# A change to a kernel

A Trainium2 kernel in raw Bass. Each change is traced through the code before it is run; then its result is given, and at the end why.

## The inputs

From the reference program:

~~~python
D_MODEL = 1024
BATCH = 1
SEQ = 1024
DEPTH = 1
CHUNK = 64
Q_BLOCK = 128
EPS = 1e-6
N_BRANCHES = 4
BRANCH_WIDTH = D_MODEL // 4
HEADS = 4
HEAD_DIM = BRANCH_WIDTH // HEADS
D_FF = 4 * D_MODEL
DN_DK = HEAD_DIM
DN_DV = HEAD_DIM
CONV_K = 4
MLA_NOPE = HEAD_DIM
MLA_ROPE = HEAD_DIM // 2
MLA_V = HEAD_DIM
MLA_Q_LORA = D_MODEL // 4
MLA_KV_LORA = D_MODEL // 8
ROPE_THETA = 10000.0
GLA_DK = HEAD_DIM // 2
GLA_DV = HEAD_DIM
GLA_RANK = 16
GLA_TAU = 16.0
FOX_DH = HEAD_DIM
IN_SIZES = (
    HEADS * (2 * DN_DK + DN_DV), HEADS * DN_DV, HEADS, HEADS,
    MLA_Q_LORA, MLA_KV_LORA, MLA_ROPE,
    HEADS * GLA_DK, HEADS * GLA_DK, HEADS * GLA_DV, HEADS * GLA_DV, GLA_RANK,
    HEADS * FOX_DH, HEADS * FOX_DH, HEADS * FOX_DH, HEADS,
)
IN_WIDTH = sum(IN_SIZES)
CTX_LEN = 256
GRID_W = 64
N_MIXERS = 4
BRANCH_W = D_MODEL // 2
MIX_W = N_MIXERS * BRANCH_W
HEAD_DIM_2 = 64
N_HEADS_A = BRANCH_W // HEAD_DIM_2
A_CONV = 4
RG_C = 8.0
B_CONV = 3
C_CONV = 31
N_IN_SLOTS = 11
def setup_inputs(seed=0):
    out = dict(first_inputs(seed))
    for name, value in second_inputs(seed + 1).items():
        if name != "x":
            out[name + "_2"] = value
    return out
def setup_inputs(seed=0):
    import zlib
    import numpy as np
    out = dict(_drawn_inputs(seed))
    spreads = {}
    factors = {'mla_q_norm': 5.526,
     'mla_kv_norm': 3.896,
     'ctx_2': 46.04,
     'mod_b_2': 3.359,
     'norm_g_2': 4.476,
     'a_br_2': 59.477,
     'a_bi_2': 42.465,
     'c_ln_g_2': 174.918,
     'c_ln_b_2': 200.0,
     'c_pw_b_2': 200.0,
     'd_b_2': 37.552,
     'd_scale_2': 8.0,
     'gla_gate_bias': 5.248,
     'c_ctx_2': 8.0}
    for name, (base, spread) in spreads.items():
        noise = np.random.default_rng([zlib.crc32(name.encode()), seed]).standard_normal(out[name].shape)
        drawn = base * np.exp(spread * noise) if base else spread * noise
        out[name] = jnp.asarray(drawn.astype(out[name].dtype))
    for name, factor in factors.items():
        out[name] = (out[name] * factor).astype(out[name].dtype)
    return out
~~~

## The kernel

This version passes the check below. Parts that the changes do not touch are left out, as marked.

~~~python
from contextlib import ExitStack
import numpy as np
import concourse.bass as bass
from concourse import mybir
F32 = mybir.dt.float32
F32R = mybir.dt.float32r
ALU = mybir.AluOpType
ACT = mybir.ActivationFunctionType
AX_X = mybir.AxisListType.X
P = 128
S = 1024
D = 1024
KT = D // P
HALF = 512
NH = S // HALF
BLK = S // P
HEADS, DH = 4, 64
CH = 64
GDK = 32
ROPE = 32
# ... lines 21 to 23 left out
GRID_W = 64
WINDOWS = (2, 4, 8, 16)
WK = 8
class Steps:
    def __init__(self, c, engine, spec):
        self.c, self.engine, self.sem, self.base = c, engine, c.steps[engine], c.base[engine]
        self.at, self.count, self.order, n = {}, {}, [], 0
        for item in spec:
            what, k = item if isinstance(item, tuple) else (item, 1)
            turns = (what,) if isinstance(what, str) else what
            for m, name in enumerate(turns):
                assert name not in self.at, name
                self.at[name], self.count[name] = (n + m + 1, len(turns)), k
            self.order += list(turns) * k
            n += k * len(turns)
        self.n, self.next = n, 0
    def place(self, name, k=None):
        k = self.count[name] - 1 if k is None else k
        assert 0 <= k < self.count[name], (name, k)
        return self.at[name][0] + k * self.at[name][1]
    def value(self, name, k=None, i=0):
        return i * self.n + (self.base + self.place(name, k))
    def value_before(self, name, i, k=None):
        assert self.base >= self.n
        return i * self.n + (self.base - self.n + self.place(name, k))
    def step(self, name):
        assert self.order[self.next] == name, (self.engine, self.order[self.next], name)
        self.next = (self.next + 1) % self.n
        return self.sem
    def end(self, iterations=1):
        assert self.next == 0, (self.engine, self.order[self.next])
        self.c.base[self.engine] = self.base + iterations * self.n
# ... lines 56 to 71 left out
        self.psum = ctx.enter_context(nc.psum_tensor("psum", [P, 8, HALF], F32))
# ... lines 73 to 88 left out
def gemm(nc, c, weights, n_units, kt, rhs, act_per_unit=0, act_epilogue=None,
         dve_per_unit=0, dve_epilogue=None, banks_read_by="act", first=0, unroll=2,
         extra_kt=0, extra_rhs=None, halves=NH, cols=HALF, then=None, background=None, pool_cuts=False,
         banks_free=None, rhs_by_unit=False, lead=None, lead_order=None):
# ... lines 93 to 125 left out
            def load(u, s, turn, q, fresh, j):
                if not fresh:
                    sp.wait_ge(c.low_ready, u + (u0 - 1))
                if not (fresh and ready):
                    sp.dma_start(c.raw[:, s, 0:w], weights[u + first]).then_inc(c.loaded[s], 16)
                if "sp" in background:
                    background["sp"](sp, q, j)
# ... lines 133 to 272 left out
    def begin(self, n, hidden, bank, then=None):
# ... lines 274 to 277 left out
        self.n, self.hidden, self.bank, self.following = n, hidden, bank, then
# ... lines 279 to 299 left out
    def pe(self, eng, upto):
        self._run("pe", self.pe_program, eng, upto - 1)
# ... lines 302 to 400 left out
    def end(self):
        assert self.planned == PORTIONS * self.n, self.planned
        for name, (program, at) in self.programs.items():
            assert at is None, (name, at)
        assert len(self.programs) == 4
# ... lines 406 to 421 left out
def vec(c, name, k=0, n=1):
# ... lines 423 to 425 left out
def bcast(ap, n):
    return ap.unsqueeze(2).broadcast_to([ap.shape[0], ap.shape[1], n])
def over_heads(ap, n=HEADS):
    return ap.unsqueeze(1).broadcast_to([ap.shape[0], n, ap.shape[1]])
def heads(ap, n=HEADS):
    return ap.rearrange("p (h m) -> p h m", h=n)
# ... lines 432 to 445 left out
    dma, vecs = Steps(c, "dma", [("load", 48)]), Steps(c, "vec", [("eps", 2)])
# ... lines 447 to 461 left out
def norm_input(nc, c, t, hidden):
    with ExitStack() as ctx:
# ... lines 464 to 471 left out
        vecs = Steps(c, "vec", ["rstd", ("scaled", half), "rstd_1", ("scaled_1", half),
                                ("low", KT * NH)])
        pes = Steps(c, "pe", [("turned", KT * NH)])
# ... lines 475 to 479 left out
        with nc.Block() as block:
# ... lines 481 to 507 left out
                    a.wait_ge(pes.sem, pes.value("turned", g))
# ... lines 509 to 515 left out
            def _(v):
# ... lines 517 to 525 left out
                for g in range(KT * NH):
                    h, k = g // KT, g % KT
                    v.wait_ge(act.sem, act.value("high", g))
                    cols = slice(h * HALF, (h + 1) * HALF)
# ... lines 530 to 558 left out
class Modulation:
# ... lines 560 to 573 left out
        self.vecs = Steps(c, "vec", [f"product{n}" for n in self.rows] + finish)
        self.act.end()
        self.vecs.end()
        self.before = list(self.turns)
        self.turns = [n + len(self.rows) // 2 for n in self.turns]
        return self
    def load(self, pool):
        pool.dma_start(self.row[:], self.t["mod_c"][self.column].partition_broadcast(P)).then_inc(
            self.row_loaded, 16)
        for m, n in enumerate(self.rows):
            if m >= 2:
                pool.wait_ge(self.act.sem, self.act.value(f"summed{n - 2}"))
            pool.dma_start(self.w[:, m % 2, :], self.t["mod_w"][n]).then_inc(
                self.loaded[m % 2], 16)
# ... lines 588 to 610 left out
        c, nc, vecs, mod = self.c, self.nc, self.vecs, self.sums
# ... lines 612 to 624 left out
def tokens_to_channels(nc, c, o_tok, out_dram, early, portions, gate=None, gain=None, norm=False,
                       out=None, meanwhile=None):
    with ExitStack() as ctx:
# ... lines 628 to 634 left out
        vecs = Steps(c, "vec", (["sums", "rstd", "scaled"] if norm else []) + [("out", 4)])
        pes = Steps(c, "pe", [("turned", 4)])
# ... lines 637 to 639 left out
        with nc.Block() as block:
# ... lines 641 to 651 left out
            def _(v):
# ... lines 653 to 663 left out
                for g in range(4):
                    t, h = g // 2, g % 2
                    cols = slice(h * HALF, (h + 1) * HALF)
                    v.wait_ge(pes.sem, pes.value("turned", g))
# ... lines 668 to 701 left out
    pes = Steps(c, "pe", [("turned", 4)])
    vecs = Steps(c, "vec", [("kept", 4)])
# ... lines 704 to 716 left out
                v.wait_ge(pes.sem, pes.value("turned", g))
# ... lines 718 to 722 left out
LEVELS = 6
DN_MASKS = 9
def delta_net(nc, c, t, hidden, small, early):
    with ExitStack() as ctx:
        proj = c.sb("dn_projected", [P, 8, S], ctx=ctx)
        o_tok = c.sb("dn_out_tokens", [P, BLK + 1, 256], ctx=ctx)
        with ExitStack() as inner:
            padded_rows = c.sb("dn_rows", [P, S + P], ctx=inner)
            rows = padded_rows[:, 0:S]
            g_tok = c.sb("dn_decay_tokens", [P, BLK, HEADS], ctx=inner)
            masks = c.sb("dn_masks", [P, DN_MASKS, P], ctx=inner)
# ... lines 734 to 742 left out
def delta_net_inputs(nc, c, t, proj, rows, g_tok, small, padded_rows, masks, select, early):
    with ExitStack() as ctx:
# ... lines 745 to 754 left out
        vecs = Steps(c, "vec", ["zero", ("conv", 24), "rstd", "relu", "soft", "g", "gc", "to_end",
                                ("unit", 4), ("g_tok", 2)])
        pes = Steps(c, "pe", ["sums", ("spread", 4), ("turned", 2)])
# ... lines 758 to 764 left out
        with nc.Block() as block:
# ... lines 766 to 775 left out
            def _(a):
                def convolved(n):
                    a.wait_ge(vecs.sem, vecs.value("conv", 4 * n + 3))
                    nc.scalar.activation(proj[:, n, :], conv[:, n % 2, :], ACT.Silu).then_inc(
# ... lines 780 to 810 left out
                nc.scalar.copy(rows[96:100, :], soft[gl, :]).then_inc(act.step("kept"), 1)
# ... lines 812 to 817 left out
            def _(v):
# ... lines 819 to 853 left out
                nc.vector.tensor_tensor(
                    small[gl, 0, :].rearrange("p (n m) -> p n m", m=CH),
                    by_chunk[:, :, CH - 1:CH].broadcast_to([4, S // CH, CH]), by_chunk,
                    ALU.subtract).then_inc(vecs.step("to_end"), 1)
# ... lines 858 to 863 left out
                for g in range(2):
                    v.wait_ge(pes.sem, pes.value("turned", g))
                    nc.vector.tensor_copy(
                        g_tok[:, 4 * g:4 * g + 4, :],
                        heads(c.psum[:, 4 + g, :])[:, :, 96:100]).then_inc(vecs.step("g_tok"), 1)
            @block.tensor
            def _(p):
# ... lines 871 to 890 left out
                p.wait_ge(act.sem, act.value("tail"))
# ... lines 892 to 903 left out
def by_parity(tile):
    return tile[:].rearrange("p (a m) n -> p a (m n)", a=2)
def delta_net_chunks(nc, c, t, proj, rows, g_tok, o_tok, masks, select, early):
    with ExitStack() as ctx:
        def sb(name, *shape):
            return c.sb("dn_" + name, [P, *shape], ctx=ctx)
        ks, qs, kb, kbe, kt, vb = (sb(n, 2, P) for n in
                                   ("k", "q", "k_beta", "k_beta_decay", "k_tail", "v_beta"))
        twice = lambda *a: (sb(*a), sb(*a))
        qds, all_ends, qks = twice("q_decay", 2, P), twice("chunk_decay", 2, 2), \
            twice("qk_turned", HEADS, P)
        dec_t, dec = sb("decay_turned", HEADS, P), sb("decay", HEADS, P)
        a_t, a_0 = sb("a_turned", HEADS, P), sb("a", HEADS, P)
        a_lev = sb("a_levels_turned", LEVELS - 1, HEADS * P)
        inv, inv_t = sb("inverse", HEADS, P), sb("inverse_turned", HEADS, P)
        prod = a_0
        toks, vb_tok = twice("keys_by_token", HEADS * P), sb("values_by_token", 256)
        w_ts, us, v_new = twice("w_turned", 2, P), twice("u", 256), sb("v_new", 256)
        state, fading = sb("state", 2, P), sb("state_decayed", 2, P)
        levels = range(1, LEVELS)
        carried = {"pe": {1: "read0", 2: "add0", 3: "read1", 4: "add1"},
                   "vec": {n + 1: [f"{x}{n // 2}" for x in (("v_new", "fade"),
                                                            ("state_a", "state_b"))[n % 2]]
                           for n in range(4)}}
        pes = Steps(c, "pe", ["kk", "tok", "qk_odd"]
# ... lines 929 to 942 stand in the diff
        ps = c.psum
        ends_view = lambda: ps[:, 0, 256:512].rearrange("p (a j n) -> p a j n", a=2, j=2)
        def hp(h):
            return slice(64 * (h % 2), 64 * (h % 2) + 64)
        def blocks(eng, body):
            for i in range(BLK):
                body(i, i % 2)
        def out_at(to):
            return slice(256 + to.start, 256 + to.stop)
        def read(j, par):
            r = slice(CH * j, CH * j + CH)
            for pair in range(2):
                to = slice(pair * P, (pair + 1) * P)
                nc.tensor.matmul(ps[r, 6, to], w_ts[par][:, pair, r], state[:, pair, :],
                                 start=True, stop=True)
                last = nc.tensor.matmul(ps[r, 1, out_at(to)], qds[par][:, pair, r], state[:, pair, :],
                                        start=(pair == 0), stop=False, skip_group_check=True)
            return last
        def add(j, par):
            r = slice(CH * j, CH * j + CH)
            for pair in range(2):
                to = slice(pair * P, (pair + 1) * P)
                nc.tensor.matmul(ps[:, 6, 256 + pair * P:256 + (pair + 1) * P],
                                 toks[par][r, 256 + pair * P:256 + (pair + 1) * P],
                                 v_new[r, to], start=True, stop=True)
            for h in range(HEADS):
                to = slice(64 * h, 64 * h + 64)
# ... lines 970 to 972 left out
        def new_values(j, par):
            r = slice(CH * j, CH * j + CH)
            return nc.vector.tensor_tensor(v_new[r, :], us[par][r, :], ps[r, 6, 0:256],
                                           ALU.subtract)
        def fade(j, par):
            return nc.vector.tensor_tensor(fading[:], state[:], bcast(all_ends[par][:, :, j], P),
                                           ALU.mult)
        def new_state(half):
            q = slice(64 * half, 64 * half + 64)
            new = ps[:, 6, 256:512].rearrange("p (a n) -> p a n", a=2)
            return nc.vector.tensor_tensor(state[q, :, q], fading[q, :, q], new[q, :, q], ALU.add)
        def spread_rows(cols):
            for n in range(6):
                nc.tensor.matmul(ps[:, n // 4, (n % 4) * P:(n % 4 + 1) * P], select[:, n, :],
                                 rows[:, cols], start=True, stop=True)
            for h in range(HEADS):
                last = nc.tensor.matmul(ps[:, 2, h * P:(h + 1) * P], select[:, 6 + h, :],
                                        rows[:, cols], start=True, stop=True)
            return last
        first_rows = c.sem("dn_first_rows_spread")
        e = early.take(PORTIONS * BLK)
        with nc.Block() as block:
            @block.sync
            def _(sp):
                early.sp(sp, e + PORTIONS * BLK)
            @block.gpsimd
            def _(g):
                for tile in (w_ts[1], toks[1], qds[1], qks[1], all_ends[1]):
                    nc.gpsimd.memset(tile[:], 0.0)
                nc.gpsimd.memset(us[1][:], 0.0).then_inc(pes.sem, pes.n)
# ... lines 1003 to 1009 stand in the diff
                            heads(a_lev[:, n - 1, :]), a_t[:], over_heads(masks[:, 3 + n, :]),
                            ALU.mult).then_inc(pool.step(f"level{n}"), 1)
# ... lines 1012 to 1043 stand in the diff
            def _(v):
# ... lines 1045 to 1106 stand in the diff
                            early.dve(v, e + PORTIONS * i)
# ... lines 1108 to 1125 stand in the diff
            def _(p):
                mm = nc.tensor.matmul
                spread_rows(slice(0, P)).then_inc(first_rows, 1)
                def body(i, par):
# ... lines 1130 to 1139 stand in the diff
                        last = mm(ps[:, bank, to_2], kb[hp(h), m, :], ks[hp(h), m, :],
                                  start=True, stop=True)
                        if h % 2 == 0:
# ... lines 1143 to 1156 stand in the diff
                    last.then_inc(pes.step("qk_odd"), 1)
                    early.pe(p, g + 6)
# ... lines 1159 to 1165 stand in the diff
                                      stop=True)
                        last.then_inc(pes.step(f"a_inverse{n}"), 1)
# ... lines 1168 to 1188 stand in the diff
                                          prod[:, h, :], start=True, stop=True)
                            last.then_inc(pes.step(f"grow{n}"), 1)
                        for h in range(HEADS):
                            last = mm(ps[:, 5, h * P:(h + 1) * P], prod[:, h, :], inv_t[:, h, :],
# ... lines 1193 to 1200 stand in the diff
                        last = mm(ps[hp(h), 3, 256 + P * (h // 2):256 + P * (h // 2) + P],
                                  tok[:, 64 * h:64 * h + 64], inv_t[:, place(h), :],
# ... lines 1203 to 1210 stand in the diff
        par = (BLK - 1) % 2
        e = early.take(6)
        with nc.Block() as block:
            @block.tensor
            def _(p):
                read(0, par).then_inc(pes.step("read0"), 1)
                early.pe(p, e + 2)
                p.wait_ge(vecs.sem, vecs.value("v_new0"))
                add(0, par).then_inc(pes.step("add0"), 1)
                early.pe(p, e + 4)
                p.wait_ge(vecs.sem, vecs.value("state_b0"))
                read(1, par).then_inc(pes.step("read1"), 1)
                early.pe(p, e + 6)
                p.wait_ge(vecs.sem, vecs.value("v_new1"))
                add(1, par).then_inc(pes.step("add1"), 1)
            @block.vector
            def _(v):
                v.wait_ge(pes.sem, pes.value("read0"))
                new_values(0, par).then_inc(vecs.step("v_new0"), 1)
                fade(0, par).then_inc(vecs.step("fade0"), 1)
                v.wait_ge(pes.sem, pes.value("add0"))
                v.wait_ge(vecs.sem, vecs.value("fade0"))
                new_state(0).then_inc(vecs.step("state_a0"), 1)
                new_state(1).then_inc(vecs.step("state_b0"), 1)
                v.wait_ge(pes.sem, pes.value("read1"))
                new_values(1, par).then_inc(vecs.step("v_new1"), 1)
            @block.scalar
            def _(a):
                a.wait_ge(pes.sem, pes.value("add1"))
                nc.scalar.copy(o_tok[:, BLK, :], ps[:, 1, 256:512]).then_inc(act.step("out"), 1)
        for s in (act, vecs, pes):
            s.end()
def gated_linear(nc, c, t, hidden, small, early):
    with ExitStack() as ctx:
        proj = c.sb("gla_projected", [P, 6, S], ctx=ctx)
# ... lines 1246 to 1248 left out
        o_tok = c.sb("gla_out_tokens", [P, BLK, 256], ctx=ctx)
        with ExitStack() as inner:
            v_tok = c.sb("gla_value_tokens", [P, BLK, 256], ctx=inner)
            channels_to_tokens(nc, c, proj[:, 2:4, :], v_tok)
            q_in, k_in, k_tail = (c.sb(n, [P, S], ctx=inner)
                                  for n in ("gla_q_in", "gla_k_in", "gla_k_tail"))
            ends = c.sb("gla_chunk_decay", [P, S // CH], ctx=inner)
# ... lines 1256 to 1260 left out
def gated_linear_inputs(nc, c, t, proj, small, q_in, k_in, k_tail, ends, early):
    with ExitStack() as ctx:
# ... lines 1263 to 1267 left out
        vecs = Steps(c, "vec", ["neg", "log", "sum", "to_end", "ends", "q_in", "k_in", "k_tail"])
        pes = Steps(c, "pe", ["gate"])
# ... lines 1270 to 1273 left out
        with nc.Block() as block:
# ... lines 1275 to 1291 left out
            def _(a):
# ... lines 1293 to 1308 left out
                nc.scalar.activation(k_tail[:], k_tail[:], ACT.Exp, scale=tau).then_inc(
# ... lines 1310 to 1312 left out
            def _(v):
# ... lines 1314 to 1319 left out
                nc.vector.tensor_tensor(soft[:], b[:], soft[:], ALU.subtract).then_inc(
# ... lines 1321 to 1327 left out
                nc.vector.tensor_tensor(
                    k_tail[:].rearrange("p (n m) -> p n m", m=CH),
                    chunks[:, :, CH - 1:CH].broadcast_to([P, S // CH, CH]), chunks, ALU.subtract).then_inc(
                    vecs.step("to_end"), 1)
                v.wait_ge(act.sem, act.value("grow"))
                nc.vector.tensor_copy(
                    ends[:], q_in[:].rearrange("p (n m) -> p n m", m=CH)[:, :, CH - 1]).then_inc(
                    vecs.step("ends"), 1)
                v.wait_ge(vecs.sem, vecs.value("ends"))
                nc.vector.scalar_tensor_tensor(q_in[:], q_in[:], GDK ** -0.5,
                                               proj[:, 0, :], ALU.mult, ALU.mult).then_inc(
                    vecs.step("q_in"), 1)
                v.wait_ge(act.sem, act.value("shrink"))
                nc.vector.tensor_tensor(k_in[:], k_in[:], proj[:, 1, :], ALU.mult).then_inc(
                    vecs.step("k_in"), 1)
                v.wait_ge(act.sem, act.value("tail"))
                nc.vector.tensor_tensor(k_tail[:], k_tail[:], proj[:, 1, :],
                                        ALU.mult).then_inc(vecs.step("k_tail"), 1)
# ... lines 1346 to 1348 left out
def gated_linear_chunks(nc, c, t, q_in, k_in, k_tail, ends, v_tok, o_tok, early):
    with ExitStack() as ctx:
        def sb(name, *shape):
            return c.sb("gla_" + name, [P, *shape], ctx=ctx)
        masks = sb("masks", P + 256)
        qb, kb, tb, vb = sb("q_block", P), sb("k_block", P), sb("tail_block", P), sb("v_block", 256)
# ... lines 1355 to 1357 left out
        vecs = Steps(c, "vec", ["k", "tail", "attn", "tail_tok", "added0", "state0", "added1",
                                "state1"])
        pes = Steps(c, "pe", ["attn", "turned", "kv0", "kv1", "read0", "read1", "out"])
# ... lines 1361 to 1364 left out
        ps = c.psum
        e = early.take(KT * BLK)
        with nc.Block() as block:
            @block.sync
            def _(sp):
                sp.dma_start(masks[:], t["gla_masks"]).then_inc(c.steps["dma"], 16)
# ... lines 1371 to 1375 left out
            def _(a):
                for i in range(BLK):
                    early.act(a, e + KT * i)
                    a.wait_ge(pes.sem, pes.value_before("out", i))
                    nc.scalar.copy(qb[:], q_in[:, bass.ds(i * P, P)]).then_inc(act.step("q"), 1)
# ... lines 1381 to 1387 left out
            def _(v):
                v.wait_ge(c.steps["dma"], d0 + 16)
                v.wait_ge(c.steps["pool"], z0 + 1)
                for i in range(BLK):
                    v.wait_ge(pes.sem, pes.value_before("turned", i))
                    nc.vector.tensor_copy(kb[:], k_in[:, bass.ds(i * P, P)]).then_inc(
# ... lines 1394 to 1396 left out
                    v.wait_ge(pes.sem, pes.value("turned", i=i))
# ... lines 1398 to 1417 left out
            def _(p):
                p.wait_ge(c.steps["pool"], z0 + 1)
                for i in range(BLK):
# ... lines 1421 to 1429 left out
                    p.wait_ge(vecs.sem, vecs.value("tail", i=i))
# ... lines 1431 to 1450 left out
                    for h in range(HEADS):
                        to = slice(64 * h, 64 * h + 64)
# ... lines 1453 to 1457 left out
def latent_attention(nc, c, t, hidden, small, early):
    with ExitStack() as ctx:
        o_tok = c.sb("mla_out_tokens", [P, BLK, 256], ctx=ctx)
# ... lines 1461 to 1471 left out
def latent_inputs(nc, c, t, latent, small, q, k, v_tok, early):
    with ExitStack() as ctx:
# ... lines 1474 to 1482 left out
        vecs = Steps(c, "vec", ["pe_cos", "pe_sin", "pe", ("rstd", 2), ("unit", 3),
                                (("cos", "sin", "rot"), HEADS), ("v", 4)])
        pes = Steps(c, "pe", [("sums", 2), ("k", 2), ("q", HEADS), ("v", 4)])
# ... lines 1486 to 1489 left out
        with nc.Block() as block:
# ... lines 1491 to 1567 left out
            def _(p):
                mm = nc.tensor.matmul
                p.wait_ge(act.sem, act.value("square"))
                for h in range(NH):
                    cols = slice(h * HALF, (h + 1) * HALF)
# ... lines 1573 to 1614 left out
def forgetting_attention(nc, c, t, hidden, small, early, plain, x):
    with ExitStack() as ctx:
        o_tok = c.sb("fox_out_tokens", [P, BLK, 256], ctx=ctx)
        with ExitStack() as middle:
            v_tok = c.sb("fox_value_tokens", [P, BLK, 256], ctx=middle)
            q, k = (c.sb(n, [P, HEADS, S], ctx=middle) for n in ("fox_q", "fox_k"))
            with ExitStack() as inner:
                proj = c.sb("fox_projected", [P, 6, S], ctx=inner)
# ... lines 1623 to 1629 left out
        def load(sp):
            for i in range(3):
                sp.dma_start(plain_tile[:, i], t["branch"][i]).then_inc(loaded[i], 16)
            load_residual(c, sp, x(), t["x"].rearrange("(b p) d -> p b d", p=P), True)
        tokens_to_channels(nc, c, o_tok, None, early, 16, out=plain_tile[:, 3], meanwhile=load)
# ... lines 1635 to 1643 left out
        vecs = Steps(c, "vec", ["neg", "log", "sum"])
# ... lines 1645 to 1715 left out
        turned = c.sb("attention_probs_turned", [P, 2, S], ctx=ctx)
# ... lines 1717 to 1734 left out
        pes, act = Steps(c, "pe", pe_spec), Steps(c, "act", act_spec)
        vecs = Steps(c, "vec", vec_spec)
# ... lines 1737 to 1739 left out
        ends, at = [], 0
# ... lines 1741 to 1863 left out
        vecs = Steps(c, "vec", [("low", 4)])
# ... lines 1865 to 1913 left out
    act, vecs = Steps(c, "act", [("high", n)]), Steps(c, "vec", [("low", n)])
# ... lines 1915 to 1941 left out
        self.vecs = Steps(c, "vec", [f"low{k}" for k in self.order])
# ... lines 1943 to 1984 left out
    vecs = Steps(c, "vec", ["zero"])
# ... lines 1986 to 2010 left out
        vecs = Steps(c, "vec", ["rstd1"] + adds + ([] if defer else ["rstd2"]) + tail)
# ... lines 2012 to 2014 left out
        pes = Steps(c, "pe", ["sum1"] + order)
        ps = c.psum
# ... lines 2017 to 2142 left out
        to, src = (x[:, :, at], source[:, :, at]) if tokens else (x[:, at, :], source[:, at, :])
# ... lines 2144 to 2168 left out
        def copy(dve, u, s, result, act_count, dve_count, q, j):
            nc.vector.tensor_copy(one(y, u), result).then_inc(c.dve_done, 1)
        modulation = Modulation(nc, c, t, sq, ctx)
        vecs = Steps(c, "vec", ["rstd"])
# ... lines 2173 to 2245 left out
        vecs = Steps(c, "vec", ["rstd", ("scaled", 2), ("low", KT)])
        pes = Steps(c, "pe", [("turned", KT)])
# ... lines 2248 to 2266 left out
                    a.wait_ge(pes.sem, pes.value("turned", k))
# ... lines 2268 to 2323 left out
        following = dict(zip(groups, groups[1:]))
        before = dict(zip(groups[1:], groups))
        pads = lambda p: [f"pad{p}{x}{n}" for x in range(2) for n in ("x", "ctx")]
        convolved = lambda g, x: [f"{n}{g}{x}" for n in ("c0", "c1", "c2", "c3")]
        a_spec = ["abs", "exp"] + pads(0)
        v_spec = ["plus2", "inverse", "ratio", "square", "first",
                  (("times", "plus"), len(RATE_TERMS) - 1), "odd", "relu", "sum", "rate", "minus",
                  "zero"] + convolved("00", 0) + convolved("00", 1)
# ... lines 2332 to 2344 left out
        act, vecs = Steps(c, "act", a_spec), Steps(c, "vec", v_spec)
        pes = Steps(c, "pe", [f"{kind}{n}" for n in tag for kind in ("r", "ig")])
# ... lines 2347 to 2574 left out
        vecs = Steps(c, "vec", names[0:22] + ["cv"] + names[22:24] + ["left", "right"]
                     + names[24:27] + ["b", "out"] + names[27:])
        acts = Steps(c, "act", ["centre", "mid"])
        b, x, val, gate = (z[:, n, :] for n in range(4))
        stt, tt = nc.vector.scalar_tensor_tensor, nc.vector.tensor_tensor
# ... lines 2580 to 2651 left out
        vecs = Steps(c, "vec", [("centred", MIX), "rstd", ("normed", MIX)])
        pes = Steps(c, "pe", ["mean", "variance"])
# ... lines 2654 to 2698 left out
        act, vecs = Steps(c, "act", [("silu", MIX), ("high", MIX)]), Steps(c, "vec", [("low", MIX)])
# ... lines 2700 to 2754 left out
        self.vecs = Steps(c, "vec", spec + ["bias3", "out3"])
        self.pes = Steps(c, "pe", [("product", MIX)])
# ... lines 2757 to 2779 left out
        g, tt, tall, wide = q // 2, self.nc.vector.tensor_tensor, self.tall, self.wide
# ... lines 2781 to 2828 left out
    def copy(dve, u, s, result, act_count, dve_count, q, j):
        nc.vector.tensor_copy(one(y, u), result).then_inc(c.dve_done, 1)
# ... lines 2831 to 2892 left out
        pes = Steps(c, "pe", ["sums", ("turned", 3), "columns", ("turned_late", BLK - 3)])
        vecs = Steps(c, "vec", ["row", "rstd", ("rows", BLK // 2)])
# ... lines 2895 to 3150 left out
~~~

## The check

Each version is built for the chip and then run in the instruction-level simulator with its race detector on. The run must end, and the outputs must be finite and agree with the reference within bounds. A version can fail by a data race, a semaphore race, a deadlock, NaN or inf, wrong values, a read of memory that it has not written, or a refusal by the build. The simulator fills memory that was never written with NaN and refuses most reads of bytes that still belong to an earlier tile.

## Change 1, to the kernel above

~~~diff
--- before.py
+++ after.py
@@ -929,14 +929,29 @@
                     + sum([[f"a_inverse{n}"] + ([carried["pe"][n]] if n < 5 else ["next_rows"])
                            + ([f"grow{n}"] if n < 5 else []) + [f"grow_turned{n}"]
                            for n in levels], []) + ["uw"])
-        act = Steps(c, "act", ["k", "q", "decay_turned", "decay", "keys_tok", "values_tok"]
-                    + [f"a_inverse{n}" for n in levels[:-1]] + ["out", f"a_inverse{LEVELS - 1}"])
-        vecs = Steps(c, "vec", ["k_beta", "v_beta", "q_decay", "k_tail", "k_beta_decay", "ends",
-                                "diff", "upper", "lower", "a_turned", "a", "a_level0",
-                                "inverse0", "a_level0t", "turned0", "qk_even", "qk_odd"]
+        first_spread, then_spread = ["k_beta", "diff", "upper"], ["lower", "v_beta", "q_decay",
+                                                                  "k_tail", "k_beta_decay", "ends"]
+        per_block = (["a_turned", "a", "a_level0", "inverse0", "a_level0t", "turned0", "qk_even",
+                      "qk_odd"]
                      + sum([[f"inverse{n}", f"turned{n}"] + carried["vec"][n]
-                            for n in levels[:-1]], [])
-                     + [f"turned{LEVELS - 1}", "w", "u"])
+                            for n in levels[:-1]], []))
+        a_spec, v_spec = ["k.0", "q.0"], [f"{n}.0" for n in first_spread + then_spread]
+        for i in range(BLK):
+            following = i + 1 < BLK
+            a_spec += [f"{n}.{i}" for n in ("decay_turned", "decay", "keys_tok", "values_tok",
+                                            "a_inverse1", "a_inverse2")]
+            a_spec += [f"k.{i + 1}", f"q.{i + 1}"] if following else []
+            a_spec += [f"{n}.{i}" for n in ("a_inverse3", "a_inverse4", "out", "a_inverse5")]
+            v_spec += [f"{n}.{i}" for n in per_block]
+            v_spec += [f"{n}.{i + 1}" for n in first_spread] if following else []
+            v_spec += [f"turned{LEVELS - 1}.{i}"]
+            v_spec += [f"{n}.{i + 1}" for n in then_spread] if following else []
+            v_spec += [f"w.{i}", f"u.{i}"]
+        act, vecs = Steps(c, "act", a_spec), Steps(c, "vec", v_spec)
+        def acted(name, i):
+            return act.value(f"{name}.{i}")
+        def made(name, i):
+            return vecs.value(f"{name}.{i}")
         pool = Steps(c, "pool", [f"level{n}" for n in levels])
         for s in (pool, pes):
             s.base += s.n
@@ -1003,7 +1018,7 @@
                 nc.gpsimd.memset(state[:], 0.0).then_inc(pool.sem, pool.n)
                 def body(i, par):
                     for n in levels:
-                        g.wait_ge(vecs.sem, vecs.value("a_turned", i=i))
+                        g.wait_ge(vecs.sem, made("a_turned", i))
                         if n == 1:
                             g.wait_ge(pes.sem, pes.value_before(f"a_inverse{LEVELS - 1}", i))
                         nc.gpsimd.tensor_tensor(
@@ -1012,32 +1027,38 @@
                 blocks(g, body)
             @block.scalar
             def _(a):
+                def load(i):
+                    cols = slice(i * P, (i + 1) * P)
+                    if i:
+                        a.wait_ge(pes.sem, pes.value("qk_odd", i=i - 1))
+                    nc.scalar.copy(ks[:], proj[:, 2:4, cols]).then_inc(act.step(f"k.{i}"), 1)
+                    nc.scalar.copy(qs[:], proj[:, 0:2, cols]).then_inc(act.step(f"q.{i}"), 1)
                 def body(i, par):
-                    cols = bass.ds(i * P, P)
-                    a.wait_ge(pes.sem, pes.value_before("qk_odd", i))
-                    nc.scalar.copy(ks[:], proj[:, 2:4, cols]).then_inc(act.step("k"), 1)
-                    nc.scalar.copy(qs[:], proj[:, 0:2, cols]).then_inc(act.step("q"), 1)
                     early.act(a, e + PORTIONS * i)
-                    a.wait_ge(vecs.sem, vecs.value("upper", i=i))
+                    a.wait_ge(vecs.sem, made("upper", i))
                     nc.scalar.activation(dec_t[:], dec_t[:], ACT.Exp).then_inc(
-                        act.step("decay_turned"), 1)
-                    a.wait_ge(vecs.sem, vecs.value("lower", i=i))
+                        act.step(f"decay_turned.{i}"), 1)
+                    a.wait_ge(vecs.sem, made("lower", i))
                     nc.scalar.activation(dec[:], dec[:], ACT.Exp, scale=-1.0).then_inc(
-                        act.step("decay"), 1)
+                        act.step(f"decay.{i}"), 1)
                     a.wait_ge(pes.sem, pes.value("tok", i=i))
-                    nc.scalar.copy(toks[par][:], ps[:, 0, :]).then_inc(act.step("keys_tok"), 1)
-                    nc.scalar.copy(vb_tok[:], ps[:, 1, 0:256]).then_inc(act.step("values_tok"), 1)
+                    nc.scalar.copy(toks[par][:], ps[:, 0, :]).then_inc(
+                        act.step(f"keys_tok.{i}"), 1)
+                    nc.scalar.copy(vb_tok[:], ps[:, 1, 0:256]).then_inc(
+                        act.step(f"values_tok.{i}"), 1)
                     for n in levels:
                         if n == LEVELS - 1:
                             a.wait_ge(pes.sem, pes.value("add1", i=i))
-                            nc.scalar.copy(
-                                o_tok[:, bass.ds(i, 1), :].rearrange("p b n -> p (b n)"),
-                                ps[:, 1, 256:512]).then_inc(act.step("out"), 1)
+                            nc.scalar.copy(o_tok[:, i, :], ps[:, 1, 256:512]).then_inc(
+                                act.step(f"out.{i}"), 1)
                         a.wait_ge(pes.sem, pes.value(f"a_inverse{n}", i=i))
                         nc.scalar.copy(prod[:], heads(ps[:, 3, :])).then_inc(
-                            act.step(f"a_inverse{n}"), 1)
+                            act.step(f"a_inverse{n}.{i}"), 1)
                         if n == 1:
                             early.act(a, e + PORTIONS * i + KT)
+                        if n == 2 and i + 1 < BLK:
+                            load(i + 1)
+                load(0)
                 blocks(a, body)
                 early.act(a, e + PORTIONS * BLK)
             @block.vector
@@ -1045,62 +1066,72 @@
                 v.wait_ge(pool.sem, pool.base)
                 v.wait_ge(pes.sem, pes.base)
                 v.wait_ge(first_rows, 1)
+                tt = nc.vector.tensor_tensor
+                rows_by = lambda bank, n: ps[:, bank, n * 256:n * 256 + 256].rearrange(
+                    "p (a n) -> p a n", a=2)
+                beta, decay, tail = rows_by(0, 0), rows_by(0, 1), rows_by(1, 0)
+                def spread_first(i):
+                    if i:
+                        v.wait_ge(pes.sem, pes.value("next_rows", i=i - 1))
+                    v.wait_ge(act.sem, acted("q", i))
+                    tt(kb[:], ks[:], beta, ALU.mult).then_inc(vecs.step(f"k_beta.{i}"), 1)
+                    gi = g_tok[:, i, :]
+                    tt(dec[:], heads(ps[:, 2, :]), bcast(gi, P), ALU.subtract).then_inc(
+                        vecs.step(f"diff.{i}"), 1)
+                    v.wait_ge(vecs.sem, made("diff", i))
+                    tt(dec_t[:], dec[:], over_heads(masks[:, 0, :]), ALU.add).then_inc(
+                        vecs.step(f"upper.{i}"), 1)
+                def spread_rest(i):
+                    cols, par = slice(i * P, (i + 1) * P), i % 2
+                    tt(dec[:], dec[:], over_heads(masks[:, 1, :]), ALU.add).then_inc(
+                        vecs.step(f"lower.{i}"), 1)
+                    tt(vb[:], proj[:, 4:6, cols], beta, ALU.mult).then_inc(
+                        vecs.step(f"v_beta.{i}"), 1)
+                    tt(qds[par][:], qs[:], decay, ALU.mult).then_inc(
+                        vecs.step(f"q_decay.{i}"), 1)
+                    tt(kt[:], ks[:], tail, ALU.mult).then_inc(vecs.step(f"k_tail.{i}"), 1)
+                    v.wait_ge(vecs.sem, made("k_beta", i))
+                    tt(kbe[:], kb[:], decay, ALU.mult).then_inc(
+                        vecs.step(f"k_beta_decay.{i}"), 1)
+                    nc.vector.tensor_copy(all_ends[par][:],
+                                          ends_view()[:, :, :, CH - 1]).then_inc(
+                        vecs.step(f"ends.{i}"), 1)
+                spread_first(0)
+                spread_rest(0)
                 def body(i, par):
-                    cols = bass.ds(i * P, P)
-                    tt = nc.vector.tensor_tensor
-                    before = 1 - par
-                    qd, ends, qk = qds[par], all_ends[par], qks[par]
-                    beta, decay = ps[:, 0, 0:256].rearrange("p (a n) -> p a n", a=2), \
-                        ps[:, 0, 256:512].rearrange("p (a n) -> p a n", a=2)
-                    tail = ps[:, 1, 0:256].rearrange("p (a n) -> p a n", a=2)
-                    v.wait_ge(pes.sem, pes.value_before("next_rows", i))
-                    v.wait_ge(act.sem, act.value("q", i=i))
-                    tt(kb[:], ks[:], beta, ALU.mult).then_inc(vecs.step("k_beta"), 1)
-                    tt(vb[:], proj[:, 4:6, cols], beta, ALU.mult).then_inc(vecs.step("v_beta"), 1)
-                    tt(qd[:], qs[:], decay, ALU.mult).then_inc(vecs.step("q_decay"), 1)
-                    tt(kt[:], ks[:], tail, ALU.mult).then_inc(vecs.step("k_tail"), 1)
-                    v.wait_ge(vecs.sem, vecs.value("k_beta", i=i))
-                    tt(kbe[:], kb[:], decay, ALU.mult).then_inc(vecs.step("k_beta_decay"), 1)
-                    nc.vector.tensor_copy(ends[:], ends_view()[:, :, :, CH - 1]).then_inc(
-                        vecs.step("ends"), 1)
-                    gi = g_tok[:, bass.ds(i, 1), :].rearrange("p b h -> p (b h)")
-                    tt(dec[:], heads(ps[:, 2, :]), bcast(gi, P), ALU.subtract).then_inc(
-                        vecs.step("diff"), 1)
-                    v.wait_ge(vecs.sem, vecs.value("diff", i=i))
-                    tt(dec_t[:], dec[:], over_heads(masks[:, 0, :]), ALU.add).then_inc(
-                        vecs.step("upper"), 1)
-                    tt(dec[:], dec[:], over_heads(masks[:, 1, :]), ALU.add).then_inc(
-                        vecs.step("lower"), 1)
+                    before, qk = 1 - par, qks[par]
                     v.wait_ge(pes.sem, pes.value("kk", i=i))
-                    v.wait_ge(act.sem, act.value("decay", i=i))
+                    v.wait_ge(act.sem, acted("decay", i))
                     tt(by_parity(a_t), ps[:, 3:6:2, 0:256], by_parity(dec_t),
-                       ALU.mult).then_inc(vecs.step("a_turned"), 1)
+                       ALU.mult).then_inc(vecs.step(f"a_turned.{i}"), 1)
                     tt(by_parity(a_0), ps[:, 3:6:2, 256:512], by_parity(dec),
-                       ALU.mult).then_inc(vecs.step("a"), 1)
-                    v.wait_ge(vecs.sem, vecs.value("a", i=i))
+                       ALU.mult).then_inc(vecs.step(f"a.{i}"), 1)
+                    v.wait_ge(vecs.sem, made("a", i))
                     tt(a_0[:], a_0[:], over_heads(masks[:, 2, :]), ALU.mult).then_inc(
-                        vecs.step("a_level0"), 1)
-                    v.wait_ge(vecs.sem, vecs.value("a_level0", i=i))
+                        vecs.step(f"a_level0.{i}"), 1)
+                    v.wait_ge(vecs.sem, made("a_level0", i))
                     tt(inv[:], over_heads(c.ident[:]), a_0[:], ALU.subtract).then_inc(
-                        vecs.step("inverse0"), 1)
+                        vecs.step(f"inverse0.{i}"), 1)
                     tt(inv_t[:], a_t[:], over_heads(masks[:, 3, :]),
-                       ALU.mult).then_inc(vecs.step("a_level0t"), 1)
-                    v.wait_ge(vecs.sem, vecs.value("a_level0t", i=i))
+                       ALU.mult).then_inc(vecs.step(f"a_level0t.{i}"), 1)
+                    v.wait_ge(vecs.sem, made("a_level0t", i))
                     tt(inv_t[:], over_heads(c.ident[:]), inv_t[:],
-                       ALU.subtract).then_inc(vecs.step("turned0"), 1)
+                       ALU.subtract).then_inc(vecs.step(f"turned0.{i}"), 1)
                     tt(by_parity(qk)[:, 0, :], ps[:, 4, 0:256],
-                       by_parity(dec_t)[:, 0, :], ALU.mult).then_inc(vecs.step("qk_even"), 1)
+                       by_parity(dec_t)[:, 0, :], ALU.mult).then_inc(vecs.step(f"qk_even.{i}"), 1)
                     v.wait_ge(pes.sem, pes.value("qk_odd", i=i))
                     tt(by_parity(qk)[:, 1, :], ps[:, 2, 0:256],
-                       by_parity(dec_t)[:, 1, :], ALU.mult).then_inc(vecs.step("qk_odd"), 1)
+                       by_parity(dec_t)[:, 1, :], ALU.mult).then_inc(vecs.step(f"qk_odd.{i}"), 1)
                     for n in levels:
                         if n < LEVELS - 1:
                             v.wait_ge(pes.sem, pes.value(f"grow{n}", i=i))
                             tt(inv[:], inv[:], heads(ps[:, 4, :]),
-                               ALU.subtract).then_inc(vecs.step(f"inverse{n}"), 1)
+                               ALU.subtract).then_inc(vecs.step(f"inverse{n}.{i}"), 1)
+                        elif i + 1 < BLK:
+                            spread_first(i + 1)
                         v.wait_ge(pes.sem, pes.value(f"grow_turned{n}", i=i))
                         tt(inv_t[:], inv_t[:], heads(ps[:, 5, :]),
-                           ALU.subtract).then_inc(vecs.step(f"turned{n}"), 1)
+                           ALU.subtract).then_inc(vecs.step(f"turned{n}.{i}"), 1)
                         if n == LEVELS - 1:
                             break
                         if n == 2:
@@ -1108,18 +1139,20 @@
                         j = (n - 1) // 2
                         if n % 2:
                             v.wait_ge(pes.sem, pes.value(f"read{j}", i=i))
-                            new_values(j, before).then_inc(vecs.step(f"v_new{j}"), 1)
-                            fade(j, before).then_inc(vecs.step(f"fade{j}"), 1)
+                            new_values(j, before).then_inc(vecs.step(f"v_new{j}.{i}"), 1)
+                            fade(j, before).then_inc(vecs.step(f"fade{j}.{i}"), 1)
                         else:
                             v.wait_ge(pes.sem, pes.value(f"add{j}", i=i))
-                            v.wait_ge(vecs.sem, vecs.value(f"fade{j}", i=i))
-                            new_state(0).then_inc(vecs.step(f"state_a{j}"), 1)
-                            new_state(1).then_inc(vecs.step(f"state_b{j}"), 1)
+                            v.wait_ge(vecs.sem, made(f"fade{j}", i))
+                            new_state(0).then_inc(vecs.step(f"state_a{j}.{i}"), 1)
+                            new_state(1).then_inc(vecs.step(f"state_b{j}.{i}"), 1)
+                    if i + 1 < BLK:
+                        spread_rest(i + 1)
                     v.wait_ge(pes.sem, pes.value("uw", i=i))
                     nc.vector.tensor_copy(
                         w_ts[par][:], ps[:, 3, 256:512].rearrange("p (a n) -> p a n", a=2)).then_inc(
-                        vecs.step("w"), 1)
-                    nc.vector.tensor_copy(us[par][:], ps[:, 3, 0:256]).then_inc(vecs.step("u"), 1)
+                        vecs.step(f"w.{i}"), 1)
+                    nc.vector.tensor_copy(us[par][:], ps[:, 3, 0:256]).then_inc(vecs.step(f"u.{i}"), 1)
                 blocks(v, body)
                 early.dve(v, e + PORTIONS * BLK)
             @block.tensor
@@ -1130,10 +1163,12 @@
                     before = 1 - par
                     tok = toks[par]
                     g = e + PORTIONS * i
-                    p.wait_ge(vecs.sem, vecs.value_before("u", i))
-                    p.wait_ge(act.sem, act.value("q", i=i))
-                    p.wait_ge(vecs.sem, vecs.value("k_beta", i=i))
-                    for h in range(HEADS):
+                    early.pe(p, g + 1)
+                    p.wait_ge(act.sem, acted("q", i))
+                    p.wait_ge(vecs.sem, made("k_beta", i))
+                    for h in (1, 3, 0, 2):
+                        if h == 0 and i:
+                            p.wait_ge(vecs.sem, made("u", i - 1))
                         bank, m = 3 + 2 * (h % 2), h // 2
                         to, to_2 = slice(m * P, (m + 1) * P), slice(256 + m * P, 384 + m * P)
                         mm(ps[:, bank, to], ks[hp(h), m, :], kb[hp(h), m, :], start=True, stop=True)
@@ -1143,14 +1178,15 @@
                             mm(ps[:, 4, to], ks[hp(h), m, :], qs[hp(h), m, :], start=True,
                                stop=True)
                     last.then_inc(pes.step("kk"), 1)
-                    p.wait_ge(vecs.sem, vecs.value("ends", i=i))
+                    early.pe(p, g + 2)
+                    p.wait_ge(vecs.sem, made("ends", i))
                     for n, src in enumerate((kbe, kt, vb)):
                         for pair in range(2):
                             q = 2 * n + pair
                             last = nc.tensor.transpose(ps[:, q // 4, (q % 4) * P:(q % 4 + 1) * P],
                                                        src[:, pair, :], c.ident[:])
                     last.then_inc(pes.step("tok"), 1)
-                    p.wait_ge(vecs.sem, vecs.value("diff", i=i))
+                    p.wait_ge(vecs.sem, made("diff", i))
                     for m in range(2):
                         last = mm(ps[:, 2, m * P:(m + 1) * P], ks[hp(1), m, :], qs[hp(1), m, :],
                                   start=True, stop=True)
@@ -1159,7 +1195,7 @@
                     for n in levels:
                         p.wait_ge(pool.sem, pool.value(f"level{n}", i=i))
                         p.wait_ge(vecs.sem,
-                                  vecs.value(f"inverse{n - 1}", i=i))
+                                  made(f"inverse{n - 1}", i))
                         for h in range(HEADS):
                             last = mm(ps[:, 3, h * P:(h + 1) * P],
                                       a_lev[:, n - 1, h * P:(h + 1) * P], inv[:, h, :], start=True,
@@ -1168,21 +1204,20 @@
                         j = (n - 1) // 2
                         if n < LEVELS - 1 and n % 2:
                             if j:
-                                p.wait_ge(vecs.sem, vecs.value("state_b0", i=i))
+                                p.wait_ge(vecs.sem, made("state_b0", i))
                             else:
-                                p.wait_ge(act.sem, act.value("values_tok", i=i))
+                                p.wait_ge(act.sem, acted("values_tok", i))
                             read(j, before).then_inc(pes.step(f"read{j}"), 1)
                         elif n < LEVELS - 1:
-                            p.wait_ge(vecs.sem, vecs.value(f"v_new{j}", i=i))
+                            p.wait_ge(vecs.sem, made(f"v_new{j}", i))
                             add(j, before).then_inc(pes.step(f"add{j}"), 1)
                         else:
-                            p.wait_ge(act.sem, act.value("out", i=i))
+                            p.wait_ge(act.sem, acted("out", i))
                             spread_rows(bass.ds((i + 1) * P, P)).then_inc(
                                 pes.step("next_rows"), 1)
                         early.pe(p, g + 5 + 2 * n)
-                        p.wait_ge(act.sem, act.value(f"a_inverse{n}", i=i))
-                        p.wait_ge(vecs.sem, vecs.value("qk_even" if n == 1 else f"turned{n - 1}",
-                                                       i=i))
+                        p.wait_ge(act.sem, acted(f"a_inverse{n}", i))
+                        p.wait_ge(vecs.sem, made("qk_even" if n == 1 else f"turned{n - 1}", i))
                         if n < LEVELS - 1:
                             for h in range(HEADS):
                                 last = mm(ps[:, 4, h * P:(h + 1) * P], inv_t[:, h, :],
@@ -1193,8 +1228,8 @@
                                       start=True, stop=True)
                         last.then_inc(pes.step(f"grow_turned{n}"), 1)
                         early.pe(p, g + 6 + 2 * n)
-                    p.wait_ge(vecs.sem, vecs.value(f"turned{LEVELS - 1}", i=i))
-                    p.wait_ge(act.sem, act.value("values_tok", i=i))
+                    p.wait_ge(vecs.sem, made(f"turned{LEVELS - 1}", i))
+                    p.wait_ge(act.sem, acted("values_tok", i))
                     for h in range(HEADS):
                         mm(ps[:, 3, 64 * h:64 * h + 64], inv_t[:, place(h), :],
                            vb_tok[:, 64 * h:64 * h + 64], start=True, stop=True)
@@ -1203,8 +1238,10 @@
                                   start=True, stop=True)
                     last.then_inc(pes.step("uw"), 1)
                 blocks(p, body)
-        for s in (act, vecs, pes, pool):
+        for s in (pes, pool):
             s.end(BLK)
+        act.end()
+        vecs.end()
         pes = Steps(c, "pe", ["read0", "add0", "read1", "add1"])
         vecs = Steps(c, "vec", ["v_new0", "fade0", "state_a0", "state_b0", "v_new1"])
         act = Steps(c, "act", ["out"])
~~~

### Trace

1. Hunks in order.
   - Specs: `act` and `vecs` become unrolled lists, with names such as `k.0` and `u.7`. `pes` and `pool` keep their per-block cycle.
   - Pool: the `a_turned` wait is renamed through `made`.
   - Scalar: `load(i)` fills `ks`, `qs`; block i+1 is loaded after `a_inverse2.i`. `o_tok` is indexed directly.
   - Vector: `spread_first` (`kb`, `dec`, `dec_t`, banks 0 and 2) moves into level 5 of the previous block. `spread_rest` (`dec`, `vb`, `qds`, `kt`, `kbe`, `all_ends`, banks 0 and 1) goes after `turned5`.
   - Tensor, first: `early.pe(p, g + 1)`; the wait on `u` moves inside the head loop, whose order becomes `(1, 3, 0, 2)`; banks 3, 4, 5.
   - Tensor, second: `early.pe(p, g + 2)`; the other waits are renamed.
   - End: `act.end()` and `vecs.end()` run once.

2. Do the unrolled specs match the issue order, as `step` asserts?
   - Scalar issues `k.0 q.0`, then for block 0: `decay_turned decay keys_tok values_tok a_inverse1 a_inverse2 k.1 q.1 a_inverse3 a_inverse4 out a_inverse5`. That equals `a_spec`. In block 7 the `k.8` pair is dropped on both sides.
   - Vector issues `k_beta diff upper` and then `lower v_beta q_decay k_tail k_beta_decay ends`. Block 0 adds the eight of `per_block`, then levels 1 to 4 with their `carried` pairs, then `k_beta.1 diff.1 upper.1`, `turned5.0`, the six of `then_spread` for block 1, `w.0`, `u.0`. That equals `v_spec`.
   - Both counters return to 0, so `end()` adds n once. No assertion fires.

3. Can the engines wait in a ring? In block 0, level 5, Vector stands at `spread_first(1)`, waiting for `next_rows` of block 0 and `q.1`.
   - `q.1` needs `qk_odd` of block 0 and stands behind `a_inverse2.0` on Scalar, both long past. `next_rows` needs `out.0`, which needs `add1`, which needs `v_new1.0`, all issued earlier.
   - Tensor then needs `a_inverse5.0` and `turned4.0` for `grow_turned5`; neither needs `k_beta.1`. `uw` needs `turned5.0`, issued right after. Block 7 skips both spreads. The printed waits form no ring.
   - The body of `early` is left out. Its added targets g+1 and g+2 lie below the g+6 that stood there already, before any later `early.act` of the same block.

4. Are buffers overwritten too soon by the earlier spreads?
   - `ks`, `qs`: `load(i + 1)` waits for `qk_odd` of block i. Tensor reached that after waiting for `made("ends", i)`, counted after `k_beta`, `q_decay` and `k_tail`. All readers are done.
   - `kb`, `vb`, `kbe`, `kt`: their Tensor readers are `kk` and `tok` of block i, before `next_rows`, which Vector waits for.
   - `dec`: the Exp in place finished before `a_turned.i`, through `acted("decay", i)`; Vector itself waits for `a` of block i, which reads `dec`, and for `fade0` of block i, counted after `qk_odd`, which reads `dec_t`.
   - `qds[(i + 1) % 2]` in block 3 is `qds[0]`, the buffer that `read(j, before)` uses in block 3 (`before` = 0). `spread_rest(4)` follows the wait on `grow_turned5` of block 3, which Tensor issues after `read1`. Closed there.
   - `all_ends[0]` is read by `fade1.3` on the same Vector queue, and Vector waits for `made("fade1", 3)` before `spread_rest(4)`.

5. Do the spread banks stay intact until read? `next_rows` writes banks 0, 1, 2. Bank 2's old reader `qk_odd.i` precedes `v_new1.i`, which `add1` and so `out.i` depend on. The next writer is `tok` of block i+1 (banks 0 and 1), after `ends`; bank 2's next writer, the odd qk product, follows `diff` too. Meanwhile Tensor's printed matmuls write banks 5 and 3 only, so Vector's reads of 0, 1, 2 share no bank with them.

6. Bank 5 is written for heads 1 and 3 before the wait on `u`. Its last reader in block i−1 is `turned5`, and `k_beta.i` now comes before `turned5.{i-1}`. Is it guarded? Tensor itself executed `p.wait_ge(vecs.sem, made(f"turned{LEVELS - 1}", i))` before `uw` of block i−1, so that read is done. Bank 3 is read by `w` and `u`; heads 0 and 2 come after `made("u", i - 1)`. For i = 0 nothing has read these banks in this block. Closed.

7. The new head order against the `kk` increment. The loop body, put together from listing and diff, is: `mm(ps[:, bank, to], ...)`, `last = mm(ps[:, bank, to_2], kb..., ks...)`, `if h % 2 == 0:` `mm(ps[:, 4, to], ks..., qs..., ...)` with no assignment. After the loop: `last.then_inc(pes.step("kk"), 1)`.
   - Old order 0, 1, 2, 3: the last head is 3, odd, so `last` is the final matmul issued, after both bank 4 writes.
   - New order, block 0:
     h=1: bank 5, columns 0:128 and 256:384.
     h=3: bank 5, 128:256 and 384:512.
     h=0: bank 3, 0:128 and 256:384, then bank 4, 0:128.
     h=2: bank 3, 128:256, then `last` = bank 3, 384:512, then bank 4, 128:256.
   - So `kk` is carried by the penultimate matmul. The bank 4 write of columns 128:256 comes after it.

8. Who reads those columns, and what orders the read? Vector's `tt(by_parity(qk)[:, 0, :], ps[:, 4, 0:256], ...)`, step `qk_even.0`, reads columns 0:256 of bank 4.
   - Waits ahead of it: `pes.value("kk", i=i)`, `acted("decay", i)`, and Vector's own `a`, `a_level0`, `a_level0t`. The wait for `qk_odd` from Tensor stands after `qk_even`.
   - Could `decay.0` bring Tensor's later progress? Scalar's printed waits there are only for `upper` and `lower`, which are Vector steps. No.
   - Could Tensor's in-order completion help? The Trainium skill's TensorE page says matmuls complete in program order, so an increment on the last covers the earlier ones. Here the write comes after the increment, so this gives nothing. The PSUM page states that engine-attached updates fire on that instruction's completion, and that TensorE and VectorE on one bank and quadrant at once collide.
   - Six Vector operations stand between the `kk` wait and `qk_even`, so in time the write probably lands first and values could be right. That is timing, not an ordering edge.
   - The pair is unordered in every block 0 to 7.

9. Remaining places. Operands keep their engines and memories: Vector reads one PSUM input per `tensor_tensor`, Scalar copies SBUF to SBUF. `o_tok[:, i, :]` is the same slice as before. The final block uses `par` = 1 with `w_ts`, `us` and `qds` of block 7; Block ends separate them. No new SBUF is allocated.

10. Weighing. Specs, cycles of waits and buffer reuse close. The fault is step 8: `kk` no longer covers the head 2 product in bank 4, columns 128:256, which `qk_even` reads with no other edge from Tensor. It exists from the first block on every schedule, and the race detector should report it. The forecast is a data race on PSUM bank 4.

Verdict before the run: it fails with a data race (chance of passing: 4 in 100).

### Result

The version failed with a data race.

~~~text
PsumBankConflict: PSUM bank conflict (core 0): DVE READ(psum) and the earlier PE WRITE(psum) both use PSUM bank 4, partitions 0-31, and nothing orders them: the earlier instruction is PE instruction #783 and engine DVE is only synchronized with PE instructions through #782.
Prior Instruction I-2174 :  PE Matmult out=[dt.float32@psum_set+2176:[[4096, 128], [1, 128]]] in=[dt.float32@dn_q_set+128:[[256, 64], [1, 128]], dt.float32@dn_k_set+128:[[256, 64], [1, 128]]] start_tensor_calc=True stop_tensor_calc=True tile_size=(64, 128) tile_position=(0, 0) 
Current Instruction I-1656 : DVE TensorTensor out=[dt.float32@dn_qk_turned_set:[[512, 128], [1, 256]]] in=[dt.float32@psum_set+2048:[[4096, 128], [1, 256]], dt.float32@dn_decay_turned_set:[[512, 128], [1, 256]]] op=AluOpType.mult  update:S[vec_steps]++1
~~~

## Trying a fix

Steps 7 and 8 found it: I-2174, PE #783, writes psum_set+2176, bank 4 column 128, for head 2; `kk` reaches DVE only through #782, so I-1656 (`qk_even`) is unordered. The increment must sit on #783; assigning it to `last` keeps the new order.

~~~diff
--- before.py
+++ after.py
@@ -1176,6 +1176,6 @@
                                   start=True, stop=True)
                         if h % 2 == 0:
-                            mm(ps[:, 4, to], ks[hp(h), m, :], qs[hp(h), m, :], start=True,
-                               stop=True)
+                            last = mm(ps[:, 4, to], ks[hp(h), m, :], qs[hp(h), m, :], start=True,
+                                      stop=True)
                     last.then_inc(pes.step("kk"), 1)
                     early.pe(p, g + 2)
~~~

With head 2 last, `last` becomes its bank 4 product, the final matmul before `kk`. Matmuls complete in order, so the increment covers banks 3, 4 and 5. No count or space changes, and no wait ring appears. What remains is a second fault that the first hid, perhaps in the left-out `early` body with its new targets; the printed buffer reuse closes, so a pass is likely. Chance of passing: 91 in 100.

The patched version passed the check.

The pass confirms that with `last` on head 2's bank 4 product nothing is left unordered in the simulator; the patched version was not run on a chip. It cures the fault, adds no instruction or wait, and gives up no part of the change. "The increment must sit on #783" is too narrow: a head order that ends on an odd head would also do. The forecast's doubt about `early` guessed at left-out lines, and no fault showed there.

## Why change 1 failed

The rule is that a completion increment on a TensorE matmul covers that matmul and the matmuls before it in the queue, not a later one. It rests on two pages of the Trainium skill: the PSUM page, where an engine-attached update fires on completion, and the TensorE page, where matmuls complete in program order. Before the change head 3 came last, so `kk` followed both bank 4 products.

On a chip no wait orders the pair either: `qk_even` could read the columns before they are written, or meet the write in one bank and quadrant, which the PSUM page forbids. Whether either would happen there was not run.

The trace in hindsight. The forecast was right. Step 7 decided it, by writing the matmuls out in the order 1, 3, 0, 2, and step 8 by ruling out every other edge to `qk_even`; its count of six Vector operations is confirmed by a recount.

One remark in step 9 needs correcting: "Scalar copies SBUF to SBUF" holds for the moved `ks` and `qs` loads, but `keys_tok`, `values_tok`, `out` and the `a_inverse` copies read `ps`, which is PSUM, before and after the change alike. Steps 3 and 5 leave aside the omitted body of `early`.

The patched version keeps the early spreads, the head order and the split `u` wait, so the reuse that steps 4 to 6 closed passed the simulator. Step 8's remark that the write "probably lands first" is an estimate that no run on a chip shows.

To carry over. When a loop's iteration order is changed, write out the final iteration and check that every matmul write that the waiting engine reads, and that no other wait covers, is the matmul carrying the completion increment or is issued before it. Include writes under a condition that are not assigned to `last`.
